# A change to a kernel

A Trainium2 kernel in raw Bass. Each change is traced through the code before it is run; then its result is given, and at the end why.

## The inputs

From the reference program:

~~~python
D_MODEL = 1024
BATCH = 1
SEQ = 512
DEPTH = 1
GRID_W = 64
PLE_DIM = 256
ATT_HEADS = 8
ATT_KV_HEADS = 2
HEAD_DIM = 128
Q_BLOCK = 128
ROPE_THETA = 10000.0
DN_HEADS = 8
DN_DK = 128
DN_DV = 128
CONV_K = 5
CHUNK = 64
EPS = 1e-6
ATT_W = ATT_HEADS * HEAD_DIM
KV_W = ATT_KV_HEADS * HEAD_DIM
DN_KW = DN_HEADS * DN_DK
DN_VW = DN_HEADS * DN_DV
IN_SIZES = (ATT_W, KV_W, KV_W, ATT_W,
            DN_KW, DN_KW, DN_VW, 2 * DN_HEADS, 2 * DN_HEADS, DN_VW,
            D_MODEL, D_MODEL)
IN_W = ATT_W + 2 * KV_W + ATT_W + 2 * DN_KW + DN_VW + 4 * DN_HEADS + DN_VW + 2 * D_MODEL
CTX_LEN = 256
GLA_HEADS = 4
GLA_DK = 64
GLA_DV = 128
GLA_WIDTH = GLA_HEADS * GLA_DV
GATE_RANK = 16
GATE_NORMALIZER = 16.0
POOL_WINDOWS = (2, 4, 8, 16)
POOL_GROUP = 128
POOL_WIDTH = POOL_GROUP * len(POOL_WINDOWS)
MIX_WIDTH = GLA_WIDTH + POOL_WIDTH
Q_COLS = GLA_HEADS * GLA_DK
K_COLS = GLA_HEADS * GLA_DK
V_COLS = GLA_WIDTH
G_COLS = GLA_WIDTH
A_COLS = 2 * GATE_RANK
OFF_K = Q_COLS
def setup_inputs(seed=0):
    out = dict(first_inputs(seed))
    for name, value in second_inputs(seed + 1).items():
        if name != "x":
            out[name + "_2"] = value
    return out
def setup_inputs(seed=0):
    import zlib
    import numpy as np
    out = dict(_drawn_inputs(seed))
    spreads = {}
    factors = {'q_norm': 7.639,
     'k_norm': 8.0,
     'ple_norm': 3.0,
     'norm1_g_2': 3.633,
     'b_decay_2': 3.991,
     'gla_norm_g_2': 23.201,
     'pool_scale_2': 15.747,
     'dn_norm': 5.037,
     'norm_post': 3.817,
     'norm2_g_2': 8.0}
    for name, (base, spread) in spreads.items():
        noise = np.random.default_rng([zlib.crc32(name.encode()), seed]).standard_normal(out[name].shape)
        drawn = base * np.exp(spread * noise) if base else spread * noise
        out[name] = __import__('jax').numpy.asarray(drawn.astype(out[name].dtype))
    for name, factor in factors.items():
        out[name] = (out[name] * factor).astype(out[name].dtype)
    return out
~~~

## The kernel

This version passes the check below. Parts that the changes do not touch are left out, as marked.

~~~python
import itertools
from contextlib import ExitStack
import numpy as np
import concourse.bass as bass
from concourse import mybir
F32 = mybir.dt.float32
U32 = mybir.dt.uint32
ALU = mybir.AluOpType
ACT = mybir.ActivationFunctionType
AXX = mybir.AxisListType.X
P = 128
SEQ, DM = 512, 1024
NT = SEQ // P
KC = DM // P
EPS = 1e-6
HD = 128
# ... lines 17 to 21 left out
CTX = 256
NTC = CTX // P
CH2 = 64
H2, DK2, DV2 = 4, 64, 128
RANK = 16
GATE_NORM = 16.0
# ... lines 28 to 38 left out
CK = 64
NCK = SEQ // CK
C_ID, C_ONE, C_EPS = 0, 128, 256
C_SEL = C_EPS + 4
C_HEAD = C_SEL + 32
C_TA, C_TB, C_SAME = C_HEAD, C_HEAD + P, C_HEAD + 2 * P
# ... lines 45 to 52 stand in the diff
C_PAIR = C_REV + EPG
C_N = C_PAIR + 4
V_PRE, V_DN, V_N1, V_N2, V_GLA, V_PS, V_BADA, V_C, V_CC = 0, 8, 9, 17, 25, 26, 30, 78, 86
V_N = 94
def shape_constants():
    i = np.arange(P)
    p, f = i[:, None], i[None, :]
    c = np.zeros((P, C_N), np.float32)
    c[:, C_ID:C_ID + P] = p == f
    c[:, C_ONE:C_ONE + P] = 1.0
    same = p // CH2 == f // CH2
    up = p < CK
    c[:, C_TA:C_TA + P] = same & np.where(up, p <= f, p >= f)
    c[:, C_TB:C_TB + P] = same & np.where(up, p >= f, p <= f)
    c[:, C_SAME:C_SAME + P] = same
    fc = np.arange(CK)[None, :]
# ... lines 69 to 78 stand in the diff
    c[:, C_IOTA:C_IOTA + CAP] = np.arange(CAP)
    c[:, C_EPS + 3] = np.where(i < P - 1, NOWHERE, 2 * SEQ)
    c[:, C_TOK:C_TOK + 2 * NT] = p + P * (np.arange(2 * NT) // 2) + SEQ * (np.arange(2 * NT) % 2) - NOWHERE
    c[:, C_LT:C_LT + P] = p < f
    c[:, C_REV:C_REV + EPG] = EPG - np.arange(EPG)
    c[:, C_SEL:C_SEL + 32] = p % 32 == np.arange(32)[None, :]
    pair = np.arange(4)[None, :]
    c[:, C_PAIR:C_PAIR + 4] = (p // 64 == pair // 2) & (p % 32 == pair % 2)
    nf = HD // 4
    inv = (np.float32(ROPE_THETA) ** (-np.arange(nf, dtype=np.float32) / np.float32(nf))).astype(np.float32)
    t = np.arange(SEQ)
    ang = np.concatenate([(t // GRID_W).astype(np.float32)[:, None] * inv,
                          (t % GRID_W).astype(np.float32)[:, None] * inv], axis=1)
    rope = np.stack([np.cos(ang), np.sin(ang)], axis=1).astype(np.float32)
    rope = np.ascontiguousarray(rope.reshape(NT, P, 2, HD // 2).transpose(1, 0, 2, 3))
    def mean(n, w):
        m = np.zeros((n, n))
# ... lines 96 to 101 left out
    pool = np.zeros((len(WINDOWS), SEQ, SEQ))
    for g, w in enumerate(WINDOWS):
        pool[g] = (np.kron(mean(SEQ // GRID_W, w), mean(GRID_W, w)) - np.eye(SEQ)).T
    pool = pool.astype(np.float32).reshape(len(WINDOWS), NT, P, SEQ).transpose(2, 0, 1, 3)
    return c, rope, np.ascontiguousarray(pool)
def weight_order():
    blocks, slot_group = [], []
    def stream(key, name, col, n):
        blocks.append((key, name, col, n))
# ... lines 111 to 144 left out
    for key, col in ((("kv2", 0), O2_K), (("kv2", 1), O2_V), (("vp2", 0), O2_V + WC), (("vp2", 1), O2_P),
                     (("g2", 0), O2_G), (("g2", 1), O2_G + WC), (("qp2", 0), O2_Q), (("qp2", 1), O2_P + WC)):
# ... lines 147 to 152 left out
def laid_out(inputs):
# ... lines 154 to 167 left out
    kept = set(a) - {name for name, _, _ in wide} - {"p", "norm_pre", "dn_norm", "norm1_g_2", "norm2_g_2",
# ... lines 169 to 172 left out
class Lane:
    def __init__(self, eng, chain):
        self.eng, self.chain = eng, chain
        self.raised, self.followed = {}, {}
        self.i, self.per, self.at = None, {}, None
    def value(self, table, sem):
        n = table[sem]
        if self.i is None or not self.per.get((id(table), sem), 0):
            return n
        return self.i * self.per[(id(table), sem)] + n
    def did(self, ins, sem=None, also=()):
        sem = self.chain if sem is None else sem
        ins.then_inc(sem, 1)
        self.raised[sem] = self.raised.get(sem, 0) + 1
        self.eng.wait_ge(sem, self.value(self.raised, sem))
        for s in also:
            self.raise_(s)
    def go(self, ins, sem=None):
        sem = self.chain if sem is None else sem
        ins.then_inc(sem, 1)
        self.raised[sem] = self.raised.get(sem, 0) + 1
    def raise_(self, sem, n=1):
        self.raised[sem] = self.raised.get(sem, 0) + n
        self.eng.sem_inc(sem, n)
    def need(self, sem, n=1):
        self.followed[sem] = self.followed.get(sem, 0) + n
        self.eng.wait_ge(sem, self.value(self.followed, sem))
    def enter(self, i, raised, followed):
        self.i = i
        self.per = {}
        for s, n in raised.items():
            self.raised.setdefault(s, 0)
            self.per[(id(self.raised), s)] = n
# ... lines 206 to 208 left out
        self.at = (dict(self.raised), dict(self.followed))
    def done(self):
        self.i, self.per = None, {}
    def leave(self, turns):
        for table, before in ((self.raised, self.at[0]), (self.followed, self.at[1])):
            for s in table:
                per = self.per.get((id(table), s), 0)
                assert table[s] - before.get(s, 0) == per, (s, table[s] - before.get(s, 0), per)
                table[s] = before.get(s, 0) + turns * per
        self.i, self.per = None, {}
def build(nc, a, out, dumps):
    ctx = ExitStack()
    with ctx:
        def sb(name, *shape):
            return ctx.enter_context(nc.sbuf_tensor(name, [P, *shape], F32))
        def sem(name):
            return ctx.enter_context(nc.semaphore(name))
        const = sb("const", C_N)
        ident = const[:, C_ID:C_ID + P]
        ones = const[:, C_ONE:C_ONE + P]
        tri = [const[:, C_TA:C_TA + P], const[:, C_TB:C_TB + P]]
# ... lines 230 to 237 stand in the diff
        spare = const[:, C_EPS + 3:C_EPS + 4]
        fold = const[:, C_SEL:C_SEL + 32]
        fold_pair = const[:, C_PAIR:C_PAIR + 4]
# ... lines 241 to 264 left out
        top = [0]
        def at(off, *shape):
            n = int(np.prod(shape))
            assert off + n <= ARENA, (off, n)
            top[0] = off + n
            v = arena[:, off:off + n]
            if len(shape) == 1:
                return v
            names = "abcde"[:len(shape)]
            return v.rearrange(f"p ({' '.join(names)}) -> p {' '.join(names)}",
                               **{k: s for k, s in zip(names[1:], shape[1:])})
# ... lines 276 to 294 left out
        top[0] = B + 76 * K
# ... lines 296 to 326 left out
        top[0] = D + 16 * K
# ... lines 328 to 367 left out
        hcT = at(16 * K, KC, CTX)
        ctxt = at(B + 56 * K, NTC, DM)
# ... lines 370 to 377 left out
        g2T = at(B + 8 * K, H2, SEQ)
        catT = at(B + 16 * K, KC, SEQ)
        k2 = at(B + 48 * K, NT + NTC, 256)
        v2 = at(top[0], NT + NTC, 512)
        p2 = at(top[0], NT, 512)
        a2T = at(top[0], SEQ + CTX)
# ... lines 384 to 387 left out
        la = at(top[0], NT + NTC, 512)
        G = top[0]
        pm = at(G, 2, NT, SEQ)
        top[0] = G + 2048
        kst_at = top[0]
        kst = at(top[0], NT + NTC, 512)
        sq4 = at(top[0], H2, SEQ)
# ... lines 395 to 401 stand in the diff
        sprev = at(16 * K, 2, 2, 8, P)
        wo23 = [extra[:, 0:KC * WC].rearrange("p (c n) -> p c n", n=WC), at(24 * K, KC, WC)]
        scm01, scm23 = at(G, 4, SEQ), at(B + 66 * K, 4, SEQ)
        scm = [scm01[:, n] for n in range(4)] + [scm23[:, n] for n in range(4)]
# ... lines 406 to 465 left out
        top[0] = Y + KC * 2 * DE
        wout = [wout01[:, 0], wout01[:, 1], at(top[0], 2, DM), at(top[0], 2, DM)]
        assert top[0] <= after_ygat
        top[0] = after_ygat
# ... lines 470 to 473 left out
        dummy = const[:, 0:DM]
        wout_early = {(RING, 0, 0): gtrow[:, :], (RING, 0, 1): const[:, C_HEAD:C_HEAD + DM],
# ... lines 476 to 499 left out
        psv = ctx.enter_context(nc.psum_tensor("psv", [P, 4, 512], F32))
        pss = ctx.enter_context(nc.psum_tensor("pss", [P, 4, 512], F32))
        names = """chain_v chain_s chain_p phase full_v free_v full_s free_s ld_const ld_vecs ld_rope
            ld_res ld_p ld_ctx ld_small ld_rowf ld_wrt ld_wo silu_z xn_ready hT_ready
            rs_in rs_out atok_ready rope_ready qkT_ready negmax_ready probs_ready probsn_ready pT_ready
            oT_ready oz_ready kT_ready ga_ready ga_step gg_ready gG_ready conv_ready silu_ready
# ... lines 506 to 512 stand in the diff
        s = {n: sem(n) for n in names}
        for n in """mix_kept kk_ready bx_ready be_ready bn_ready bsub_ready rhs_ready ex_ready e_ready cc_ready z_ready
                tte_ready tt_ready vb_ready r_ready vn_ready kdec_ready st_ready o_ready at_pre at_ready sum_ready qs_ready tap_ready rk_in rk_out bt_ready
# ... lines 516 to 529 left out
        for key, name, col, n in blocks:
            if n == 32:
                weights.append((key, a["w_db"].rearrange("p (c n) -> p c n", n=n), KC, n))
                continue
# ... lines 534 to 537 left out
        slot_of, before, turn_of, last = [], [], [], {}
        for end, many in slot_group:
            start = len(slot_of)
            for n in range(start, end):
                own = sum(weights[i][0] == "plep" for i in range(start, n))
                k = 4 if weights[n][0] == "plep" else (n - start - own) % many
                slot_of.append(k)
                before.append(last.get(k, (-1, 0))[0])
                turn_of.append(last.get(k, (-1, 0))[1] + 1)
# ... lines 547 to 629 left out
        def corner_c(v, u, j, n):
            o, c = {U_KV: ((k2, 0), (v2, 0)), U_VP: ((v2, WC), (p2, 0)), U_QP: ((q2tok, 0), (p2, WC))}[u][j]
# ... lines 632 to 634 left out
        def intra_job(n, hg):
            return V_CONV + 27 + 10 * n + (6 if n < NCK - 1 else 0) + hg
        def step_of(n):
            return (0, n) if n < NCK // 2 else (1, NCK - 1 - n)
        def chunk(q, x):
            c = NCK - 1 - q if x else q
            return slice(c * CK, (c + 1) * CK)
        HX = [slice(0, CK), slice(CK, P)]
        def off_block(g, x):
            lower = x == g
            i, j = (32, 0) if lower else (0, 32)
            return slice(x * CK + i, x * CK + i + 32), slice(x * CK + j, x * CK + j + 32), j, i
# ... lines 647 to 654 left out
        def over(v, m):
            return v.unsqueeze(1).broadcast_to([P, m, v.shape[1]])
        def by4(v):
            return v.rearrange("p (h n) -> p h n", h=4)
        S_DECAY = 191
        S_NORM = 225
        def reach(g, t):
            above = WINDOWS[g] // 2
# ... lines 663 to 683 stand in the diff
                b = inv_b[HX[x], g, :]
                rows_ = b.unsqueeze(2).broadcast_to([CK, 32, 32]) if x == g else b.unsqueeze(1).broadcast_to([CK, 32, 32])
                L.did(V.tensor_tensor(o, o, rows_, ALU.mult))
        def ones_of(L, V, g):
# ... lines 688 to 699 left out
        def await_stage(eng, n):
            eng.wait_ge(s["phase"], 3 * n)
            for r, many in stage_products[n].items():
                eng.wait_ge(s["full_" + r], many)
        block = ctx.enter_context(nc.Block())
        @block.tensor
        def _(pe):
# ... lines 707 to 711 left out
            def bank(r):
                n = jobs[r]
                if n >= 4:
                    pe.wait_ge(s["free_" + r], n - 3)
                jobs[r] += 1
                return banks[r][:, n % 4, :]
# ... lines 718 to 745 left out
            def seven(u, x, part, term, first=False, by_token=False, lower=lambda: None, w=None):
# ... lines 747 to 755 left out
                def half(o, l, r, new, sig):
                    if by_token:
                        l, r = r, l
                    for j in range(2):
                        for c in range(4):
                            m = mm(o[:, j * HALF_T:(j + 1) * HALF_T], l[:, c, j * P:(j + 1) * P], r[:, c, :],
                                   start=new and j == 0 and c == 0, stop=j == 1 and c == 3,
                                   skip_group_check=True)
# ... lines 764 to 917 left out
            def key_query(n):
                g, q = step_of(n)
                o = bank("v")
                for h in range(NH):
                    for x in range(2):
                        ck = chunk(q, x)
# ... lines 924 to 984 left out
            for j in range(24 + 2):
# ... lines 986 to 1018 left out
                if j in KK_AT:
                    pe.wait_ge(s["silu_ready"], NH)
                    for q in KK_AT[j]:
                        o = bank("s")
                        for h in range(NH):
                            for x in range(2):
                                ck = chunk(q, x)
# ... lines 1026 to 1032 left out
            for n in range(NCK):
                more = n + 1 < NCK
                if n:
                    for hg in range(2):
                        pe.wait_ge(s["st_ready"], 4 * (n - 1) + 2 * hg + 2)
# ... lines 1038 to 1091 left out
            L.need(s["hc_ready"], NTC)
            L.need(s["half_ready"], NTC)
            wk, wv = slot(("kv2", 0)), slot(("kv2", 1))
            for t in range(NTC):
                token_tile("s", wk, t, hcT)
            for t in range(NTC):
                token_tile("s", wv, t, hcT)
            wv1 = slot(("vp2", 0))
            for t in range(NTC):
# ... lines 1101 to 1110 left out
            for src, n in ((h2T, SEQ), (hcT, CTX)):
# ... lines 1112 to 1120 left out
            assert jobs["s"] == S_DECAY, jobs["s"]
            for t in range(NT + NTC):
                mm(bank("s"), a2T[:, t * P:(t + 1) * P], wdec, start=True, stop=True).then_inc(s["full_s"], 1)
            seven(U_QP, h2T, part_c, term_c, by_token=True)
# ... lines 1125 to 1139 stand in the diff
                pe.wait_ge(s["ld_pm", g % 2], 16 * (g // 2 + 1))
                o = bank("v")
                for k in range(NT):
                    lo, hi = reach(g, k)
                    m = mm(o[:, lo:hi], p2[:, k, g * P:(g + 1) * P], pms[g][:, k, lo:hi], start=k == 0,
                           stop=k == NT - 1, skip_group_check=True)
# ... lines 1146 to 1150 left out
            L.need(s["la_ready"], NT + NTC)
# ... lines 1152 to 1169 left out
            def gate_row(c0):
                o = bank("s")
                for c in range(4):
                    m = mm(o[:, c * P:(c + 1) * P], mod[:, 16 + c0 + c, 0:1].broadcast_to([P, P]), ident,
# ... lines 1174 to 1203 stand in the diff
                    for t in range(NT):
                        tk = slice(t * P, (t + 1) * P)
                        m = [mm(o[hh][:, tk], kb[HX[hh], d, m2, tk], qb[HX[hh], d, m2, tk], start=True, stop=True)
# ... lines 1207 to 1227 stand in the diff
            wo2 = [slot(("wo2", 0)), slot(("wo2", 1))] + wo23
            pe.wait_ge(s["ld_wo"], 32)
            def logits(t):
                o = bank("v")
                L.need(s["h3_ready"])
# ... lines 1233 to 1238 left out
            def turn_x3(t):
                L.need(s["x3_raw"])
                turn_features(x3[:, t, :])
            L.need(s["sq2_ready"], H2)
            o = bank("s")
            for h in range(H2):
# ... lines 1245 to 1248 left out
            for b in range(4):
                for c in range(4, KC):
                    mm(first[b][:, 0:WC], catT[:, c, 0:P], wo2[b][:, c, :], start=(c == 4), stop=False)
                if b == 1:
                    L.need(s["o2_ready"])
                    assert jobs["s"] == S_NORM, jobs["s"]
                    for h in range(H2):
                        hq = slice(h * 32, (h + 1) * 32)
                        mm(bank("s"), fold[hq, 0:1].broadcast_to([32, P]), rr[hq, :], start=True, stop=True)\
                            .then_inc(s["full_s"], 1)
            L.need(s["cat_ready"], 4)
# ... lines 1260 to 1346 left out
            with pe.Fori(0, rounds) as r:
                round_v, round_s = [0], [0]
                def vbank():
                    n = v0 + round_v[0]
                    round_v[0] += 1
                    pe.wait_ge(s["free_v"], r * (4 * NP) + (n - 3))
                    return psv[:, n % 4, :]
                def sbank():
                    n = s0 + round_s[0]
                    round_s[0] += 1
                    pe.wait_ge(s["free_s"], r * (2 * NP) + (n - 3))
# ... lines 1358 to 1414 left out
            for t in MASKED:
# ... lines 1416 to 1419 left out
                if t in FOLDED:
                    for n, rows_ in enumerate((x3[:, t, :], ygat[:, 0, t, :], ygat[:, 1, t, :])):
                        if n:
                            pe.wait_ge(s["x3_raw"], NT + n)
# ... lines 1424 to 1429 left out
        def _(sp):
# ... lines 1431 to 1433 left out
            def stream_to(key):
                while True:
                    n = issued[0]
                    k, src, _, _ = weights[n]
                    if before[n] >= 0:
                        r, many = products_by["block", before[n]]
                        sp.wait_ge(s["full_" + r], many)
# ... lines 1441 to 1459 left out
            def save(t):
                sp.wait_ge(s["x3_ready"], t + 1)
                sp.dma_start(xn_dram[t * P:(t + 1) * P, :], x3n[:, t, :]).then_inc(s["ld_tile", t], 16)
                sp.dma_start(x3_dram[t * P:(t + 1) * P, :], x3[:, t, :]).then_inc(s["ld_tile", t], 16)
            def third_pair(t):
                sp.wait_ge(s["ld_tile", t], 48)
                sp.wait_ge(s["half_ready"], 2 * NT + NTC + t + 1)
# ... lines 1467 to 1540 left out
            r, many = products_by["block", len(weights) - 1]
            sp.wait_ge(s["full_" + r], many)
# ... lines 1543 to 1611 left out
        def _(act):
# ... lines 1613 to 1615 left out
            def full():
                L.need(s["full_s"])
                seen[0] += 1
                return pss[:, (seen[0] - 1) % 4, :]
# ... lines 1620 to 1641 left out
            def turned(dst, t, gains, shifts):
                b = full()
                for c in range(4, KC):
                    o, src = dst[:, c, t * P:(t + 1) * P], b[:, (c - 4) * P:(c - 3) * P]
                    g = gains[:, c:c + 1]
                    if shifts is None:
                        ins = A(o, src, ACT.Copy, scale=g)
                    else:
                        ins = A(o, src, ACT.Identity, scale=g, bias=shifts[:, c:c + 1])
# ... lines 1651 to 1654 left out
            act.dma_start(const[:, 0:C_HEAD], a["c_masks"][:, 0:C_HEAD]).then_inc(s["ld_const"], 16)
# ... lines 1656 to 1680 left out
            def other_of(u, n, dst, func, sig=None, corner=corner):
                j, half = ((1, 1), (0, 1), (1, 0))[n]
# ... lines 1683 to 1688 left out
            def head_squares(u, j, n, sig):
                for tile in range(2 * n, 2 * n + 2):
                    for h in range(2 * (SEVEN[u][1] + j), 2 * (SEVEN[u][1] + j) + 2):
                        ins = A(jA[:, (2 * (tile % 2) + h % 2) * HD:(2 * (tile % 2) + h % 2 + 1) * HD], atok[:, tile, h * HD:(h + 1) * HD],
# ... lines 1693 to 1777 left out
            def off_second(n):
# ... lines 1779 to 1781 left out
                for x in range(2):
                    _, jb, _, ic = off_block(g, x)
                    L.did(A(dTT[jb, n % 2, :, ic:ic + 32], b[jb, 0:256].rearrange("p (h n) -> p h n", h=NH), ACT.Copy,
                            scale=-1.0), s["tt_ready"] if x else None, [s["free_s"]] if x else [])
# ... lines 1786 to 1825 left out
            for n in range(NCK):
                more = n + 1 < NCK
                g, q = step_of(n)
                for hg in range(2):
                    if 0 < n:
                        act.wait_ge(s["st_ready"], 4 * (n - 1) + 2 * hg + 2)
# ... lines 1832 to 1835 left out
                if n:
                    for hg in range(2):
# ... lines 1838 to 1840 left out
                        for h in range(hg * 4, hg * 4 + 4):
                            o = dQS[:, h, :] if g else oacc[:, q, h, :]
                            ins = A(o, b[:, (h % 4) * HD:(h % 4 + 1) * HD], ACT.Copy, scale=coef(co_eG, g, q, h))
# ... lines 1844 to 1856 left out
            act.wait_ge(s["vb_ready"], 2 * NCK)
# ... lines 1858 to 1925 left out
            corner_of(U_KV, None, ACT.Copy, corner_c)
# ... lines 1927 to 1931 left out
            corner_of(U_VP, None, ACT.Copy, corner_c)
# ... lines 1933 to 1937 left out
            for t in range(NT + NTC):
                L.need(s["absz_ready"])
                L.did(A(zabs[t], zabs[t], ACT.Exp, scale=-1.0))
            L.need(s["full_s"], NT + NTC)
            seen[0] += NT + NTC
            hold_third(U_QP, held_d)
            for t in range(NT + NTC):
                L.did(A(zabs[t], zabs[t], ACT.Ln, bias=one), s["lz_ready"])
            corner_of(U_QP, None, ACT.Copy, corner_c)
            L.did(A(ss[:, 60:61], eps, ACT.Exp))
            act.sem_inc(s["phase"])
            for n in range(4):
                d, m2 = divmod(n, 2)
                if n == 2:
                    act.wait_ge(s["la_ready"], 4)
                    for j in range(2):
                        evict(q2T[:, j, :], SEQ, "k2_ready", ACT.Copy, scale=DK2 ** -0.5)
# ... lines 1955 to 1967 stand in the diff
            for g in range(4):
                b = full()
                L.did(A(catT[:, 4 + g, :], b, ACT.Copy, scale=cols[:, V_PS + g:V_PS + g + 1]), s["cat_ready"], [s["free_s"]])
# ... lines 1971 to 1976 stand in the diff
                L.did(A(sq4[:, h, :], b, ACT.Square), s["sq2_ready"])
                L.did(A(catT[:, h, :], b, ACT.Copy), s["rt2_ready"], [s["free_s"]])
            evict(rr, SEQ, "rt2_ready", ACT.Sqrt, bias=eps, scale=1.0 / DV2)
            L.need(s["full_s"], H2)
            seen[0] += H2
# ... lines 1982 to 1988 left out
            L.need(s["lg_ready"])
            L.did(A(lexp, lexp, ACT.Exp), s["lexp_ready"])
            for c0 in (0, 512):
                evict(rowg[:, c0:c0 + 512], 512, "lexp_ready")
            b = full()
            L.did(A(row_f[:, NP:], b[:, NP:ROUNDS * NP], ACT.Copy), s["lexp_ready"], [s["free_s"]])
# ... lines 1995 to 1999 left out
            def hid_turned(k, job):
                L.need(s["full_s"])
                L.did(A(hidT[:, k, :, :], pss[:, (q0 + job) % 4, 0:2 * P].rearrange("p (c n) -> p c n", c=2),
                        ACT.Copy), None, [s["hidT_ready"], s["free_s"]])
            raised = {s["sil_ready"]: NP, s["hidT_ready"]: NP, s["free_s"]: NP, s["chain_s"]: 2 * NP, s["mask_kept"]: 1}
            followed = {s["full_s"]: 2 * NP, s["sil_used"]: NP, s["mask_turned"]: 1}
            rounds = rounds_of(act)
            with act.Fori(0, rounds) as r:
                L.enter(r, raised, followed)
# ... lines 2009 to 2022 left out
            def root_of(n):
# ... lines 2024 to 2027 left out
                else:
                    act.wait_ge(s["x3_ready"], NT + n + 1 - sum(u in FOLDED for u in END[:n]))
# ... lines 2030 to 2033 left out
            for t in FOLDED:
                act.wait_ge(s["ld_tile", t], 96)
                for k in range(2):
                    ins = A(ygat[:, k, t, :], ygat[:, k, t, :], ACT.Copy, scale=ewt[:, t, k:k + 1])
# ... lines 2038 to 2041 left out
        def _(pool):
            L = Lane(pool, s["chain_p"])
            TT = nc.gpsimd.tensor_tensor
# ... lines 2045 to 2078 left out
            def keys(n, hg):
                g, q = step_of(n)
                if n:
                    pool.wait_ge(s["st_ready"], 4 * (n - 1) + 2 * hg + 2)
# ... lines 2083 to 2197 left out
            parts(U_KV, part_c, second_terms)
            last_part(U_KV, part_c)
            nc.gpsimd.memset(wdec, 0.0).then_inc(s["zeroed"], 1)
            for u in range(U_VP, U_QP + 1):
# ... lines 2202 to 2207 stand in the diff
                    bounds_check=SEQ, oob_is_err=False).then_inc(s[f"xg_k{k}"], 16)
            def scatter(k, rows_):
                nc.gpsimd.indirect_dma_start(
                    y_dram, bass.IndirectOffsetOnAxis(ycol[:, k:k + 1], 0), rows_, None,
                    bounds_check=2 * SEQ, oob_is_err=False).then_inc(s[f"st_y{k}"], 16)
            def list_rows(col, k, rows_):
                nc.gpsimd.tensor_copy(col[:, k:k + 1], rows_).then_inc(s["icol_ready"], 1)
# ... lines 2215 to 2231 left out
            later = slice(NP, ROUNDS * NP)
# ... lines 2233 to 2235 left out
            L.did(TT(row_k[:, later], row_k[:, later], row_f[:, later], ALU.add))
# ... lines 2237 to 2239 left out
            L.did(TT(last_in, last_in, ewt, ALU.mult))
# ... lines 2241 to 2267 left out
        def _(dve):
# ... lines 2269 to 2271 left out
            def full():
                L.need(s["full_v"])
                seen[0] += 1
                return psv[:, (seen[0] - 1) % 4, :]
# ... lines 2276 to 2284 left out
            def mul(o, x, y, *sig):
                L.did(V.tensor_tensor(o, x, y, ALU.mult), *sig)
            def add(o, x, y, *sig):
                L.did(V.tensor_tensor(o, x, y, ALU.add), *sig)
            def scale(o, x, c, *sig):
# ... lines 2290 to 2412 left out
            dve.wait_ge(s["free_v"], L.raised[s["free_v"]])
# ... lines 2414 to 2533 left out
            def right_side(n, hg, b, also):
                g, q = step_of(n)
                dve.wait_ge(s["vb_ready"], 2 * n + hg + 1)
                for h in range(hg * 4, hg * 4 + 4):
                    ins = V.scalar_tensor_tensor(dVB[:, h, :], b[:, (h % 4) * HD:(h % 4 + 1) * HD],
# ... lines 2539 to 2543 left out
            for n in range(NCK):
# ... lines 2545 to 2560 left out
                if more:
                    for hg in range(2):
                        for x in range(2):
# ... lines 2564 to 2566 left out
                                L.did(V.tensor_copy(state[:, d, hg * 4:hg * 4 + 4, :], by4(b)), s["st_ready"],
                                      [s["free_v"]])
                                continue
                            for h in range(hg * 4, hg * 4 + 4):
                                v = state[:, d, h, :]
                                ins = V.scalar_tensor_tensor(v, v, coef(co[:, 6 + x, :], g, q, h),
# ... lines 2573 to 2726 left out
            dve.wait_ge(s["half_ready"], 2 * NT + NTC)
# ... lines 2728 to 2733 left out
            for c0, n in ((0, SEQ), (SEQ, CTX)):
                b = full()
                L.did(V.tensor_copy(a2T[:, c0:c0 + n], b[:, 0:n]), s["a2_ready"], [s["free_v"]])
# ... lines 2737 to 2741 left out
            for t in range(NT + NTC):
                dve.wait_ge(s["full_s"], S_DECAY + t + 1)
                add(la[:, t, :], pss[:, (S_DECAY + t) % 4, :], bdec, None, [s["free_s"]])
            for t in range(NT + NTC):
                z = la[:, t, :]
                L.did(V.scalar_tensor_tensor(zabs[t], z, -1.0, z, ALU.mult, ALU.max), s["absz_ready"])
            add_second(U_QP, held_d)
            for t in range(NT + NTC):
                L.need(s["lz_ready"])
                z = la[:, t, :]
# ... lines 2752 to 2754 left out
            def decayed(n):
                d, m2 = divmod(n, 2)
                L.need(s["bexp_ready"], 2)
                mul(qb[:, d, m2, :], q2T[:, m2, :], eb[:, n % 2, :])
                mul(kb[:, d, m2, :], k2T[:, m2, :], enb[:, n % 2, :], s["qb_ready"])
            def pooled(g):
                L.did(V.tensor_copy(pmTs[:, g, :], full()), s["mT_ready"], [s["free_v"]])
            def state_keys(t):
                L.need(s["kexp_ready"])
                kv = kst[:, t, :].rearrange("p (d n) -> p d n", d=2)
                mul(kv, kv, k2[:, t, :].unsqueeze(1).broadcast_to([P, 2, 256]), s["kst_ready"])
            dve.wait_ge(s["k2_ready"], 4)
            decayed(0)
            pooled(0)
            decayed(1)
            decayed(2)
            decayed(3)
            pooled(1)
            for t in STATES[0:4]:
                state_keys(t)
            pooled(2)
            for t in STATES[4:6]:
# ... lines 2777 to 2802 stand in the diff
                L.did(V.scalar_tensor_tensor(o, o, cols[:, V_GLA:V_GLA + 1], g2T[:, h, :], ALU.mult, ALU.mult))
            L.need(s["rt2_ready"])
            L.did(V.reciprocal(rr, rr), s["o2_ready"])
            for h in range(H2):
                dve.wait_ge(s["full_s"], S_NORM + H2)
                mul(catT[:, h, :], catT[:, h, :], pss[:, (S_NORM + h) % 4, :], s["cat_ready"], [s["free_s"]])
# ... lines 2809 to 2811 left out
            def turned_x3(t):
                turned(h3T, t, gain[:, 16:24], None, "h3_ready")
            def logits(t):
                b = full()
                L.did(V.scalar_tensor_tensor(lg[:, t, :], b[:, 0:NG + NE], ss[:, t:t + 1], lshift, ALU.mult, ALU.add),
                      s["free_v"])
# ... lines 2818 to 2820 left out
            for t in range(NT):
                for b2 in range(4):
                    if t and b2 == 2:
                        turned_x3(t - 1)
                    cs = slice(b2 * WC, (b2 + 1) * WC)
                    b = full()
                    mul(tmp, b[:, 0:WC], gtrow[:, cs], s["free_v"])
                    add(x1[:, t, cs], x1[:, t, cs], tmp, s["x3_raw"] if b2 == 3 else None)
# ... lines 2829 to 2832 left out
                if t < NT - 1:
                    norm(t)
                    scale(x3n[:, t, :], x3[:, t, :], ss[:, t:t + 1], s["x3_ready"])
# ... lines 2836 to 2862 left out
            L.did(V.tensor_tensor(lexp[:, :, NG], e2, e1, ALU.subtract), s["lg_ready"])
# ... lines 2864 to 2886 left out
            L.did(V.tensor_reduce(tmax[:, 2:3], b[:, NT * NE:(NT + 1) * NE], AXX, ALU.max), s["free_v"])
# ... lines 2888 to 2913 left out
            def to_xe(b, k, h):
                o = xe[:, k, h * 4:h * 4 + 4, :]
                for c in range(4):
                    ins = V.tensor_scalar(o[:, c, :], b[:, c * P:(c + 1) * P], gsp[:, 0, h * 4 + c:h * 4 + c + 1],
# ... lines 2918 to 2931 left out
            raised = {s["hid_ready"]: NP, s["free_v"]: 4 * NP, s["free_s"]: NP, s["sil_used"]: NP, s["xe_ready"]: 2 * NP,
# ... lines 2933 to 3003 left out
~~~

## The check

Each version is built for the chip and then run in the instruction-level simulator with its race detector on. The run must end, and the outputs must be finite and agree with the reference within bounds. A version can fail by a data race, a semaphore race, a deadlock, NaN or inf, wrong values, a read of memory that it has not written, or a refusal by the build. The simulator fills memory that was never written with NaN and refuses most reads of bytes that still belong to an earlier tile. The race detector takes semaphore waits and drains, with what follows from them, as order. Queue order serves between TensorE's matmuls and transposes, except in the row-tile case below; on another engine it does not order a compute instruction's write after an earlier compute instruction's read, whatever the distance. It also counts as data races, when nothing orders them, two engines on one PSUM bank and 32-partition quadrant, reads included; two matmuls from different row tiles of one tiling mode into one bank and quadrant; and two Pool instructions in which different Q7 cores both read or both write the same 16 partitions, the cores being counted from each operand's start partition. A wait on an engine's compute instruction covers its earlier compute instructions. Most reads of SBUF or PSUM bytes last written under another tensor's name are refused, padding included.

## Change 1, to the kernel above

~~~diff
--- before.py
+++ after.py
@@ -45,8 +45,10 @@
 C_TC = C_HEAD + 3 * P
 C_DG = C_TC + 2 * CK
 C_BLE = C_DG + CK
-C_BGE, C_BGT, C_BLT = C_BLE + P, C_BLE + 2 * P, C_BLE + 3 * P
-C_IOTA = C_BLE + 4 * P
+C_BGE, C_BGT = C_BLE + P, C_BLE + 2 * P
+C_SUMS = C_BLE + 3 * P
+GSUM = P + 2
+C_IOTA = C_SUMS + 2 * GSUM
 C_TOK = C_IOTA + CAP
 C_LT = C_TOK + 2 * NT
 C_REV = C_LT + P
@@ -69,10 +71,15 @@
     c[:, C_TC:C_TC + CK] = np.where(up, p % CK <= fc, p % CK >= fc)
     c[:, C_TC + CK:C_TC + 2 * CK] = np.where(up, p % CK >= fc, p % CK <= fc)
     c[:, C_DG:C_DG + CK] = (p % CK) // 32 == fc // 32
-    c[:, C_BLE:C_BLE + P] = same & (p <= f)
-    c[:, C_BGE:C_BGE + P] = same & (p >= f)
-    c[:, C_BGT:C_BGT + P] = same & (p > f)
-    c[:, C_BLT:C_BLT + P] = same & (p < f)
+    every_bit = np.full((P, P), 0xFFFFFFFF, np.uint32).view(np.float32)
+    c[:, C_BLE:C_BLE + P] = np.where(p <= f, every_bit, np.float32(0))
+    c[:, C_BGE:C_BGE + P] = np.where(p >= f, every_bit, np.float32(0))
+    c[:, C_BGT:C_BGT + P] = p > f
+    for d, (sums, half) in enumerate(((p <= f, p < CH2), (p >= f, p >= CH2))):
+        o = C_SUMS + d * GSUM
+        c[:, o:o + P] = sums.astype(np.float32) - half
+        c[:, o + P:o + P + 1] = 1.0
+        c[:, o + P + 1:o + P + 2] = half
     c[:, C_EPS] = EPS
     c[:, C_EPS + 1] = HD * EPS
     c[:, C_EPS + 2] = 1.0
@@ -230,8 +237,9 @@
         same = const[:, C_SAME:C_SAME + P]
         tri64 = [const[:, C_TC + g * CK:C_TC + (g + 1) * CK] for g in range(2)]
         diag32 = const[:, C_DG:C_DG + CK]
-        blk = [const[:, C_BLE:C_BLE + P], const[:, C_BGE:C_BGE + P]]
-        blk_rest = [const[:, C_BGT:C_BGT + P], const[:, C_BLT:C_BLT + P]]
+        kept = [const[:, C_BLE:C_BLE + P].bitcast(U32), const[:, C_BGE:C_BGE + P].bitcast(U32)]
+        sums_of = [const[:, C_SUMS + d * GSUM:C_SUMS + (d + 1) * GSUM] for d in range(2)]
+        rest_of = [const[:, C_BGT:C_BGT + P], const[:, C_LT:C_LT + P]]
         eps = const[:, C_EPS:C_EPS + 1]
         eps128 = const[:, C_EPS + 1:C_EPS + 2]
         one = const[:, C_EPS + 2:C_EPS + 3]
@@ -395,7 +403,7 @@
         top[0] -= H2 * SEQ
         eb = at(top[0], 2, SEQ)
         enb = at(top[0], 2, SEQ)
-        dec2 = at(top[0], 2, 2, 12)
+        dec2 = at(top[0], 2, 2, NT + NTC, 2)
         swork = at(top[0], 2, 2, 2, P)
         qb = at(0, 2, 2, SEQ)
         kb = at(8 * K, 2, 2, SEQ)
@@ -506,7 +514,7 @@
             half_ready row_ready sq_ready on_ready dz_ready mixT_ready sums_ready
             x1_ready x1T_ready x2_ready mod_ready h2_ready hc_ready mT_ready
             k2_ready a2_ready absz_ready lz_ready la_ready bexp_ready qb_ready kexp_ready kst_ready
-            sprev_ready sc_ready o2_ready sq2_ready rt2_ready cat_ready x3_raw x3_ready h3_ready lg_ready
+            sprev_ready sc_ready scm_ready o2_ready sq2_ready rt2_ready cat_ready x3_raw x3_ready h3_ready lg_ready
             lexp_ready ld_out half_win win_used wout_used ld_gs yb_ready hidT_ready sil_ready hid_ready out_ready picked_ready icol_ready rows_saved first_ready
             table_ready index_ready xg_k0 xg_k1 xe_ready st_y0 st_y1
             turns_ready sil_used zeroed dbp_ready mask_turned mask_kept last_ready""".split()
@@ -663,21 +671,16 @@
             below = WINDOWS[g] - 1 - above
             r = P // GRID_W
             return max(0, r * t - below) * GRID_W, min(SEQ // GRID_W, r * t + r + above) * GRID_W
-        def chunk_at(d, n):
-            c = n if n < 4 else n - 4
-            if d:
-                c = (3 if n < 4 else 7) - c
-            return (NT if n < 4 else 0) + c // 2, c % 2
-        def chunk_col(d, n):
-            t, u = chunk_at(d, n)
-            return 2 * t + u
+        def tile_at(d, n):
+            if n < NTC:
+                return NT + (NTC - 1 - n if d else n)
+            return NT + NTC - 1 - n if d else n - NTC
         def state_at(d, m2, n):
-            if n < 4:
+            if n < NTC:
                 return swork[:, n % 2, d, m2, :]
-            if n == 12:
-                return None
-            t, u = chunk_at(d, n)
-            return sprev[:, d, m2, 2 * t + u, :]
+            return sprev[:, d, m2, tile_at(d, n), :]
+        LAST_STATE = NT + NTC - 1
+        DELTA_STATES = 4 * (NCK - 1)
         def scale_rows(eng, L, V, g):
             for x in range(2):
                 o = inv_N[HX[x], g, :, :]
@@ -1125,15 +1128,18 @@
             def decay_sums(n):
                 d, m2 = divmod(n, 2)
                 col = d * 256 + m2 * P
-                for t0, many in ((0, NT), (NT, NTC)):
-                    o = bank("s")
-                    for t in range(many):
-                        m = mm(o[:, t * P:(t + 1) * P], la[:, t0 + t, col:col + P], blk[d], start=True, stop=True)
+                for tiles in (range(NT - 1), range(NT - 1, NT + NTC)):
+                    o, at_ = bank("s"), 0
+                    for t in tiles:
+                        r = sums_of[d] if t < NT else sums_of[d][:, P:]
+                        n_ = GSUM if t < NT else 2
+                        m = mm(o[:, at_:at_ + n_], la[:, t, col:col + P], r, start=True, stop=True)
+                        at_ += n_
                     m.then_inc(s["full_s"], 1)
             def decay_rests(t):
                 o = bank("s")
                 for d in range(2):
-                    m = mm(o[:, d * 256:(d + 1) * 256], blk_rest[d], la[:, t, d * 256:(d + 1) * 256],
+                    m = mm(o[:, d * 256:(d + 1) * 256], rest_of[d], la[:, t, d * 256:(d + 1) * 256],
                            start=True, stop=True)
                 m.then_inc(s["full_s"], 1)
             def pool(g):
@@ -1174,30 +1180,29 @@
                            start=True, stop=True)
                 m.then_inc(s["full_s"], 1)
             L.need(s["k2_ready"])
-            for n in range(12):
-                if n in (0, 4, 6):
+            for n in range(LAST_STATE):
+                if n in (0, 2, 3):
                     L.need(s["kst_ready"], 2)
-                for g in {0: (0, 1), 1: (2,), 2: (3,)}.get(n, ()):
+                for g in {0: (0, 1), 1: (2, 3)}.get(n, ()):
                     pool_out(g)
-                if n in (3, 5):
-                    gate_row(0 if n == 3 else 4)
-                if n == 9:
+                if n in (2, 3):
+                    gate_row(0 if n == 2 else 4)
+                if n == 4:
                     pe.wait_ge(s["ld_wrt"], 32)
                     o = bank("s")
                     product(o[:, 0:NG + NE], [(mod[:, 24 + c, 0:1].broadcast_to([P, P]), wrt[:, c, :])
                                               for c in range(KC)]).then_inc(s["full_s"], 1)
                 for d in range(2):
-                    t, u = chunk_at(d, n)
+                    t = tile_at(d, n)
                     o = bank("v")
-                    tok = slice(u * CH2, (u + 1) * CH2)
                     for m2 in range(2):
                         for hh in range(2):
                             h = 2 * m2 + hh
-                            m = mm(o[HX[hh], m2 * P:(m2 + 1) * P], kst[tok, t, d * 256 + h * 64:d * 256 + (h + 1) * 64],
-                                   v2[tok, t, h * P:(h + 1) * P], start=True, stop=True)
+                            m = mm(o[HX[hh], m2 * P:(m2 + 1) * P], kst[:, t, d * 256 + h * 64:d * 256 + (h + 1) * 64],
+                                   v2[:, t, h * P:(h + 1) * P], start=True, stop=True)
                     m.then_inc(s["full_v"], 1)
-                if n % 2 == 0 and n < 2 * H2:
-                    m2, d = divmod(n // 2, 2)
+                if n < 2 * 2:
+                    m2, d = divmod(n, 2)
                     if n == 0:
                         L.need(s["qb_ready"], 4)
                     o = [bank("v"), bank("v")]
@@ -1207,21 +1212,22 @@
                              for hh in range(2)]
                     for hh in range(2):
                         m[hh].then_inc(s["full_v"], 1)
-            L.need(s["sc_ready"], 2 * H2)
-            L.need(s["sprev_ready"])
             for m2 in range(2):
+                L.need(s["scm_ready"], 2)
                 o = [bank("s"), bank("s")]
+                for hh in range(2):
+                    h = 2 * m2 + hh
+                    for t in range(NT):
+                        tk = slice(t * P, (t + 1) * P)
+                        mm(o[hh][:, tk], v2[:, t, h * P:(h + 1) * P], scm[2 * h][:, tk],
+                           start=t == 0, stop=False, skip_group_check=True)
+                if m2 == 0:
+                    L.need(s["sprev_ready"], 2 * 2 * NT)
                 for d in range(2):
-                    for hh in range(2):
-                        h = 2 * m2 + hh
-                        for t in range(NT):
-                            tk = slice(t * P, (t + 1) * P)
-                            mm(o[hh][:, tk], v2[:, t, h * P:(h + 1) * P], scm[2 * h + d][:, tk],
-                               start=(d == 0 and t == 0), stop=False, skip_group_check=True)
-                    for c in range(8):
-                        ck = slice(c * CH2, (c + 1) * CH2)
-                        m = [mm(o[hh][:, ck], sprev[HX[hh], d, m2, c, :], qb[HX[hh], d, m2, ck], start=False,
-                                stop=(d == 1 and c == 7), skip_group_check=True) for hh in range(2)]
+                    for t in range(NT):
+                        tk = slice(t * P, (t + 1) * P)
+                        m = [mm(o[hh][:, tk], sprev[HX[hh], d, m2, NT + t, :], qb[HX[hh], d, m2, tk], start=False,
+                                stop=(d == 1 and t == NT - 1), skip_group_check=True) for hh in range(2)]
                 for hh in range(2):
                     m[hh].then_inc(s["full_s"], 1)
             products_by["attention", 0] = jobs["s"]
@@ -1955,13 +1961,19 @@
                 b = full()
                 if n >= 2:
                     act.wait_ge(s["qb_ready"], n - 1)
-                L.did(A(eb[:, n % 2, :], b, ACT.Exp, scale=1.0 / GATE_NORM))
-                L.did(A(enb[:, n % 2, :], b, ACT.Exp, scale=-1.0 / GATE_NORM))
-                ends = b.rearrange("p (c i) -> p c i", i=CH2)[:, :, CH2 - 1 if d == 0 else 0]
-                L.did(A(dec2[:, d, m2, 0:8], ends, ACT.Exp, scale=1.0 / GATE_NORM), s["bexp_ready"], [s["free_s"]])
+                b = b[:, 0:(NT - 1) * GSUM].rearrange("p (t i) -> p t i", i=GSUM)
+                most = slice(0, (NT - 1) * P)
+                L.did(A(eb[:, n % 2, most].rearrange("p (t i) -> p t i", i=P), b[:, :, 0:P], ACT.Exp,
+                        scale=1.0 / GATE_NORM))
+                L.did(A(enb[:, n % 2, most].rearrange("p (t i) -> p t i", i=P), b[:, :, 0:P], ACT.Exp,
+                        scale=-1.0 / GATE_NORM))
+                L.did(A(dec2[:, d, m2, 0:NT - 1, :], b[:, :, P:GSUM], ACT.Exp, scale=1.0 / GATE_NORM), s["bexp_ready"],
+                      [s["free_s"]])
                 b = full()
-                ends = b[:, 0:CTX].rearrange("p (c i) -> p c i", i=CH2)[:, :, CH2 - 1 if d == 0 else 0]
-                L.did(A(dec2[:, d, m2, 8:12], ends, ACT.Exp, scale=1.0 / GATE_NORM), s["bexp_ready"], [s["free_s"]])
+                L.did(A(eb[:, n % 2, (NT - 1) * P:], b[:, 0:P], ACT.Exp, scale=1.0 / GATE_NORM))
+                L.did(A(enb[:, n % 2, (NT - 1) * P:], b[:, 0:P], ACT.Exp, scale=-1.0 / GATE_NORM))
+                L.did(A(dec2[:, d, m2, NT - 1:, :].rearrange("p t k -> p (t k)"), b[:, P:P + 2 * (1 + NTC)], ACT.Exp,
+                        scale=1.0 / GATE_NORM), s["bexp_ready"], [s["free_s"]])
             for t in STATES:
                 evict(kst[:, t, :], 512, "kexp_ready", ACT.Exp, scale=1.0 / GATE_NORM)
             L.did(A(ss[:, 60:61], eps, ACT.Sqrt))
@@ -1971,6 +1983,13 @@
             for c0 in (0, 512):
                 evict(gtrow[:, c0:c0 + 512], 512, None)
             evict(lshift, NG + NE, None)
+            for n in range(NTC, NT + NTC):
+                for d in range(2):
+                    t = tile_at(d, n)
+                    act.wait_ge(s["st_ready"], DELTA_STATES + 2 * (n - NTC) + d + 1)
+                    for m2 in range(2):
+                        L.did(A(sprev[:, d, m2, NT + t, :], sprev[:, d, m2, t, :], ACT.Copy,
+                                scale=dec2[:, d, m2, t, 1:2]), s["sprev_ready"])
             L.need(s["qb_ready"], 4)
             for h in range(H2):
                 b = full()
@@ -2202,6 +2221,10 @@
                 parts(u, part_c)
                 last_part(u, part_c)
             pool.sem_inc(s["phase"], 2)
+            for m2 in range(2):
+                L.need(s["sc_ready"], 4)
+                for h in (2 * m2, 2 * m2 + 1):
+                    L.did(TT(scm[2 * h], scm[2 * h], scm[2 * h + 1], ALU.add), s["scm_ready"])
             def gather(k, rows_):
                 nc.gpsimd.indirect_dma_start(
                     xg[:, k, :], None, xn_dram, bass.IndirectOffsetOnAxis(rows_, 0),
@@ -2777,26 +2800,21 @@
                 state_keys(t)
             pooled(3)
             L.did(V.memset(swork[:, 0, :, :, :], 0.0))
-            for n in range(12):
+            assert L.raised[s["st_ready"]] == DELTA_STATES, L.raised[s["st_ready"]]
+            for n in range(LAST_STATE):
                 for d in range(2):
                     b = full()
-                    c = chunk_col(d, n)
-                    if n == 11:
-                        L.raise_(s["free_v"])
-                        continue
-                    ins = [V.scalar_tensor_tensor(state_at(d, m2, n + 1), state_at(d, m2, n), dec2[:, d, m2, c:c + 1],
+                    t = tile_at(d, n)
+                    ins = [V.scalar_tensor_tensor(state_at(d, m2, n + 1), state_at(d, m2, n), dec2[:, d, m2, t, 0:1],
                                                   b[:, m2 * P:(m2 + 1) * P], ALU.mult, ALU.add) for m2 in range(2)]
                     L.go(ins[0])
-                    if d:
-                        L.did(ins[1], s["free_v"])
-                    else:
-                        L.go(ins[1], s["free_v"])
-                if n % 2 == 0 and n < 2 * H2:
-                    m2, d = divmod(n // 2, 2)
+                    L.did(ins[1], s["st_ready"] if n + 1 >= NTC else None, [s["free_v"]])
+                if n < 2 * 2:
+                    m2, d = divmod(n, 2)
                     for hh in range(2):
                         b = full()
-                        mul(by4(scm[2 * (2 * m2 + hh) + d]), by4(b), over(blk[d], 4), s["sc_ready"], [s["free_v"]])
-            L.raise_(s["sprev_ready"])
+                        L.did(V.tensor_tensor(by4(scm[2 * (2 * m2 + hh) + d].bitcast(U32)), by4(b.bitcast(U32)),
+                                              over(kept[d], 4), ALU.bitwise_and), s["sc_ready"], [s["free_v"]])
             for h in range(H2):
                 L.need(s["rt2_ready"])
                 o = catT[:, h, :]
~~~

### Trace

1. Hunks in order.
 - Constants: `C_BLT` goes; `C_SUMS`, `GSUM`=130 arrive; `C_IOTA` and what follows move.
 - `shape_constants`: BLE/BGE become bit masks over 128 tokens, BGT loses `same`, two sum tables are added.
 - Views `kept` (U32), `sums_of`, `rest_of`.
 - `dec2` becomes [2,2,6,2].
 - Semaphore `scm_ready`.
 - `tile_at`, `state_at`, `LAST_STATE`, `DELTA_STATES`.
 - PE `decay_sums`, `decay_rests`: s banks, new column layout.
 - PE state loop: 5 trips, K=128; attention product reordered, needing `scm_ready` and 16 of `sprev_ready`.
 - ACT: exponentials from the new layout; 16 scaled copies into `sprev[..., NT + t, :]`.
 - Pool: adds pairs of `scm`.
 - DVE: 5 trips, `st_ready` signals, masking by AND.

2. Constant columns. C_HEAD=256+4+32=292, C_TC=676, C_DG=804, C_BLE=868, C_BGE=996, C_BGT=1124, C_SUMS=1252, C_IOTA=1252+260=1512 (formerly 1380). Growth is 132 floats, 528 bytes a partition; the SBUF total cannot be formed. The early output-weight buffer `const[:, C_HEAD:C_HEAD + DM]` covers 292 to 1316. Does it reach a live table? IOTA, TOK and LT lie above it; the masks and sums inside it belong to attention. The DMA's gate is left out. `rest_of[1]` now uses `C_LT` (`p < f`), still written by `c[:, C_LT:C_LT + P] = p < f`. No collision.

3. Decay algebra. For d=0, table column f is `(p<=f) - (p<64)`, so the product is G_f − G_63; column 128 is the tile total and 129 the first half's sum. For d=1 the halves swap. Queries carry exp(G_f−G_half), keys its inverse, so scores depend on the difference. The inter-tile term lacks exp(G_half), supplied by `scale=dec2[:, d, m2, t, 1:2]`. State decay uses index 0, the total. `rest_of` with k>m or k<m gives the sum past the key. The query and key exponents span at most 64 tokens, as with the old chunks. The algebra holds.

4. PSUM layout of `decay_sums`. Bank one: t=0,1,2 at 0, 130, 260, ending at 390. ACT reads `0:(NT - 1) * GSUM`=390. Bank two: t=3 at 0..130, t=4 at 130..132, t=5 at 132..134. ACT reads 0:128, then 128:134, six values into `dec2[:, d, m2, 3:, :]`, 3×2: total then half. Every column read is written. Each `start=True` clears bits only, the columns written are disjoint, and nothing accumulates here; as the Trainium skill's PSUM page says, data stays. `bexp_ready` rises twice per n, matching DVE's `L.need(s["bexp_ready"], 2)`, the second after both eb parts. Reuse at n≥2 still waits `qb_ready`.

5. Do the masks pose a NaN danger? Each kept entry is 0xFFFFFFFF, a NaN as fp32. The visible consumer takes `kept[d]` as U32, with PSUM and output viewed as U32 in `ALU.bitwise_and`; raw-bit mode keeps 32-bit lanes exact. One PSUM tensor input, a 4-byte SBUF output: legal. A masked score, even an infinite one, becomes +0. `dummy = const[:, 0:DM]` spans columns 868 to 1023 of the mask; its use is left out, so that cannot be judged.

6. State loop. d=0 tiles for n=0..5: 4,5,0,1,2,3; d=1: 5,4,3,2,1,0. `kst_ready` needs at n=0,2,3 consume six in the groups {4,5}, {0,3}, {1,2}; the old needs at 0,4,6 met the same groups. Trip n=0 reads the zeroed `swork` slot 0 and writes slot 1; n=1 reads slot 1 and writes `sprev` at tiles 0 and 3; n=4 writes n=5, tiles 3 and 0. `tile_at(d,5)` has no delta, rightly. Each reader follows the `did` wait on its writer. With `L.go(ins[0])`, the wait on ins[1] covers ins[0].

7. Bank order v. PE trip: delta d0, delta d1, then two score banks for n<4. DVE takes exactly these with `full()`. Trip n=0: 4 banks; n=3: 4; n=4: 2. `free_v` is raised after every read. Deltas: outputs on partitions 0-63 and 64-127 are column tiles, K=128 in each, so no two row tiles meet. Bank s keeps its number: 8 sums, 6 rests, 4 pool, 2 gate, 1 logit shift, 4 attention. ACT eats pool 4, gate 2, shift 1 in PE's order, and S_NORM's assertion, on PE's own count, is unaffected.

8. `st_ready`. Earlier raises: 7×2×2=28=DELTA_STATES, asserted. Trips n=1..4 add 8, reaching 36. ACT at n=2,d=0 waits 29, met by DVE's n=1,d=0; at n=5,d=1 waits 28+6+2=36, met by n=4,d=1. One engine raises them, each after the previous was waited on, so no count is ambiguous. `sprev_ready`: 4×2×2=16, PE needs 2·2·NT=16. A left-out waiter on `sprev_ready` cannot be judged.

9. `sprev` memory. Raw states occupy 0..3, scaled copies 4..7, of 8. DVE's next trip reads raw tiles while ACT reads them: two reads, no conflict. ACT's write over former contents (hcT) follows `st_ready`, which follows `full_v` from PE matmuls issued after PE's hcT reads; PE completes matmuls in order. `wo23`'s second buffer shares 24K upward; its load gate is left out, but `products_by["attention", 0]` is still set after the last reader.

10. Pool adds. DVE raises `sc_ready` twice for each of n=0,1 (m2=0) and n=2,3 (m2=1); Pool needs 4 and 4. Operands are SBUF, all 128 partitions from 0, so each core keeps its own partitions; each `did` waits. PE needs 2 `scm_ready` per m2, raised for h=2m2 and 2m2+1. PE reads `scm[2 * h]`, the sum of both directions. `scm01` was `pm`'s first half: DVE's masking comes after `pooled(3)`, whose `full_v` covers the pool matmuls. `scm23`, now written at n=2, lies where `p2` was, whose readers are the same pool matmuls.

11. Is there a cycle? ACT parks on `st_ready` 36 after evicting all s banks up to lshift; PE's trip 4 needs those banks, DVE's frees and `ld_wrt`; DVE needs neither ACT nor Pool in the loop. PE then needs Pool, which needs DVE alone. ACT's copies release `sprev_ready`. No cycle.

12. Attention accumulation. Bank o[hh] starts at t=0; the other three tiles find clear bits and overwrite, then both directions' sprev products add. Row tile HX[hh] writes only bank o[hh], so two 64-row tiles never share a bank. The signal rides on the last product.

13. Weighing. No fault is found. The riskiest new access is ACT's write and PE's read of `sprev[..., NT + t, :]`, closed by `act.wait_ge(s["st_ready"], DELTA_STATES + ...)` and `L.need(s["sprev_ready"], 2 * 2 * NT)`. Residual risks are the NaN-patterned mask under left-out readers, and space. The forecast is a pass.

Verdict before the run: it passes the check (chance of passing: 80 in 100).

### Result

The version produced NaN or inf.

~~~text
NonfiniteError: c_masks has 16512 nan elements, 9.008379888268156%
~~~

## Trying a fix

The message names the input `c_masks`: 16512 of its elements are NaN, 9.008 percent, and names no instruction. `shape_constants` stores `every_bit`, 0xFFFFFFFF viewed as float32, wherever `p <= f` or `p >= f`. Each triangle with its diagonal holds 128*129/2 = 8256 entries; the two give 16512. C_N is 1432, so the table holds 183296 elements, which matches the percentage. The change's `np.where(p <= f, every_bit, ...)` and its twin set it off; the use as U32 comes too late. A repair that keeps the table loaded as floats and keeps `ALU.bitwise_and` needs finite entries in the table and still full-width masks for the AND, since a finite float's bits cannot preserve every exponent. Going back to multiplication would turn a masked infinity into NaN. Storing -1.0 and converting it to int32 in place on VectorE supplies all ones without extra space.

~~~diff
--- before.py
+++ after.py
@@ -6,4 +6,5 @@
 F32 = mybir.dt.float32
 U32 = mybir.dt.uint32
+I32 = mybir.dt.int32
 ALU = mybir.AluOpType
 ACT = mybir.ActivationFunctionType
@@ -72,7 +73,6 @@
     c[:, C_TC + CK:C_TC + 2 * CK] = np.where(up, p % CK >= fc, p % CK <= fc)
     c[:, C_DG:C_DG + CK] = (p % CK) // 32 == fc // 32
-    every_bit = np.full((P, P), 0xFFFFFFFF, np.uint32).view(np.float32)
-    c[:, C_BLE:C_BLE + P] = np.where(p <= f, every_bit, np.float32(0))
-    c[:, C_BGE:C_BGE + P] = np.where(p >= f, every_bit, np.float32(0))
+    c[:, C_BLE:C_BLE + P] = np.where(p <= f, -1.0, 0.0)
+    c[:, C_BGE:C_BGE + P] = np.where(p >= f, -1.0, 0.0)
     c[:, C_BGT:C_BGT + P] = p > f
     for d, (sums, half) in enumerate(((p <= f, p < CH2), (p >= f, p >= CH2))):
@@ -2801,4 +2801,6 @@
             pooled(3)
             L.did(V.memset(swork[:, 0, :, :, :], 0.0))
+            for c0 in (C_BLE, C_BGE):
+                L.did(V.tensor_copy(const[:, c0:c0 + P].bitcast(I32), const[:, c0:c0 + P]))
             assert L.raised[s["st_ready"]] == DELTA_STATES, L.raised[s["st_ready"]]
             for n in range(LAST_STATE):
~~~

Every table entry becomes finite, and the conversion of -1.0 to int32 gives 0xFFFFFFFF while 0 stays 0. Both copies are waited on before the first AND, and they raise only `chain_v`, which the lane counts. VectorE alone is seen reading these columns here. The new risks are a left-out reader such as one of `dummy`, and the in-place dtype conversion. The input check stopped the run early, so a later race may still show. Chance of passing: 75 in 100.

The patched version produced NaN or inf.

~~~text
NonfiniteError: const has 11462 nan elements, 8.74481201171875%
~~~

### A second try, on top of the first

The first fault is gone, and one that it hid now shows: the conversion runs, but its place is bad. That first text also misread a size. C_IOTA is 1512, so the 183296 elements fit the 1432 columns of a load likely starting at `C_HEAD`, not C_N. The new message counts 11462 NaN in a view of `const`; 8.7448 percent gives 131072 elements, or 1024 columns. That is `dummy = const[:, 0:DM]`. The converted `C_BLE` table at 868 to 995 has 8256 NaN patterns. Columns 996 to 1023 hold the first 28 of `C_BGE`: 128 down to 101, or 3206. Together they give 11462. A left-out reader likely takes `dummy` as float32. Both masks must lie above column 1023; exchanging their place with the finite BGT and sum tables supplies that without space.

~~~diff
--- before.py
+++ after.py
@@ -46,9 +46,10 @@
 C_TC = C_HEAD + 3 * P
 C_DG = C_TC + 2 * CK
-C_BLE = C_DG + CK
-C_BGE, C_BGT = C_BLE + P, C_BLE + 2 * P
-C_SUMS = C_BLE + 3 * P
+C_BGT = C_DG + CK
+C_SUMS = C_BGT + P
 GSUM = P + 2
-C_IOTA = C_SUMS + 2 * GSUM
+C_BLE = C_SUMS + 2 * GSUM
+C_BGE = C_BLE + P
+C_IOTA = C_BGE + P
 C_TOK = C_IOTA + CAP
 C_LT = C_TOK + 2 * NT
~~~

BGT now starts at 868, the sums at 996, BLE at 1256 and BGE at 1384; C_IOTA stays 1512 and C_N is unchanged. `dummy` then holds only finite tables, and VectorE's conversion no longer writes under it. The early weight buffer ends at 1316 and still overlaps part of BLE, whose last read comes before that of BGE. Its gate is left out, as are the bounds of the constant load above `C_HEAD`. A later race may still be hidden. Chance of passing: 77 in 100.

The patched version passed the check.

The run confirms that a finite table, masks converted on VectorE and a place above the span of `dummy` pass together; it was not run on a chip. The first try alone did not pass, and the move alone was not run. The patch keeps the AND with the same mask bits, at the price of two copies. It removes the NaN patterns that the check refused; it does not change what the AND computes. That `dummy` has a float32 reader remains a guess at left-out lines, though the count of NaN elements fits its columns exactly.

## Why change 1 failed

The first message names `c_masks`, an array of floats that the kernel reads. Its 183296 elements are 1432 columns, fewer than the table has, so the part tested is likely the source of one load, whose line is left out. What the kernel loads as floats must be finite, and no arithmetic is needed for that failure. Before the change these masks held 0 and 1, which are finite both in the input and in `const`.

The second message gives a second rule: finite input is not enough, since a view of `const` that the check tests as floats must be free of NaN patterns too. That fault lay in the change from the start, and the first refusal hid it.

On a chip the failing masks would likely work. The Trainium skill's page on DVE scalar operands and raw-bit mode says that raw bits pass and AND is exact on the 32-bit lane, and the AND is the only printed use of these masks. `dummy = const[:, 0:DM]` also covers part of them, and its use is left out. Not run on a chip.

The trace in hindsight. Step 5 is wrong. It noted that "Each kept entry is 0xFFFFFFFF, a NaN as fp32", then judged only the visible consumer, `ALU.bitwise_and` on U32 views. It assumed that a NaN pattern matters only where arithmetic reads it as a float. But `c = np.zeros((P, C_N), np.float32)` makes the table itself a float array, and the kernel loads it as `a["c_masks"]`. The check lists NaN or inf among its failures.

The same step gave the overlap of `dummy` rightly and left it open. The second run bore that risk out, and the patched version moves both masks out of that span.

Step 9 also needs a correction: it gives `hcT` as the former contents of `sprev`. `hcT` has 8·256 = 2048 floats a partition and `sprev` 2·2·8·128 = 4096, so that argument covers only the first half.

Step 13 forecast a pass and took the accesses of `sprev` for the riskiest part, and the run refutes that forecast. It did list the NaN-patterned mask as a residual risk, but tied it to left-out readers.

To carry over. When a change stores bit masks in a float constant table, check what each pattern is as a float, since this check refuses NaN patterns in most of what is read as floats, even where the only printed use of the masks is a bitwise AND. Integer masks made by the kernel from finite entries avoided that here, once they lay outside `dummy`. A wider float view may still overlap such masks, as the early weight buffer does here; what counts is whether NaN patterns are there when it is read.
